# A change to a kernel

A Trainium2 kernel in raw Bass. Each change is traced through the code before it is run; then its result is given, and at the end why.

## The inputs

From the reference program:

~~~python
D_MODEL = 1024
BATCH = 1
SEQ = 512
DEPTH = 2
GRID_W = 64
CTX_LEN = 256
N_MIXERS = 2
N_GLA_LAYERS = (DEPTH + 1) // 2
N_MLA_LAYERS = DEPTH // 2
EPS = 1e-6
GLA_HEADS = 4
GLA_DK = D_MODEL // 2 // GLA_HEADS
GLA_DV = D_MODEL // GLA_HEADS
GLA_GATE_RANK = 16
GLA_GATE_NORMALIZER = 16.0
GLA_CHUNK = 64
GLA_IN = 2 * GLA_HEADS * GLA_DK + 2 * GLA_HEADS * GLA_DV
MLA_HEADS = 8
MLA_NOPE = 128
MLA_ROPE = 64
MLA_QK = MLA_NOPE + MLA_ROPE
MLA_V = 128
MLA_Q_RANK = 384
MLA_KV_RANK = 256
MLA_DOWN = MLA_Q_RANK + MLA_KV_RANK + MLA_ROPE
ROPE_THETA = 10000.0
ROPE_FREQS = MLA_ROPE // 4
Q_BLOCK = 128
D_FF = 2816
CONV_W = 3
HEAD_DIM = 64
SWA_Q_HEADS = 8
SWA_KV_HEADS = 2
WINDOW = 128
BLOCK = 128
DIFF_HEADS = 4
DIFF_QK_DIM = 64
DIFF_V_DIM = 2 * DIFF_QK_DIM
D_FF_2 = ((8 * D_MODEL // 3 + 127) // 128) * 128
CONV_WIDTH = 3
NEG = -1e30
SWA_Q = SWA_Q_HEADS * HEAD_DIM
SWA_KV = SWA_KV_HEADS * HEAD_DIM
DIFF_Q = DIFF_HEADS * 2 * DIFF_QK_DIM
DIFF_V = DIFF_HEADS * DIFF_V_DIM
def setup_inputs(seed=0):
    out = dict(first_inputs(seed))
    for name, value in second_inputs(seed + 1).items():
        if name != "x":
            out[name + "_2"] = value
    return out
def setup_inputs(seed=0):
    import zlib
    import numpy as np
    out = dict(_drawn_inputs(seed))
    spreads = {}
    factors = {'gla_gate_b': 4.126,
     'gla_out_norm': 4.358,
     'mla_q_lora_norm': 8.0,
     'mla_kv_lora_norm': 3.168,
     'mla_q_norm': 8.0,
     'mla_k_norm': 8.0,
     'ffn_conv_b': 3.029,
     'qn_a_2': 8.0,
     'kn_a_2': 8.0,
     'sink_2': 8.0,
     'qn_b_2': 5.516,
     'kn_b_2': 5.922,
     'lk2_2': 4.175,
     'subln_2': 3.916,
     'g_ffn_2': 3.25,
     'conv_b_2': 4.673}
    for name, (base, spread) in spreads.items():
        noise = np.random.default_rng([zlib.crc32(name.encode()), seed]).standard_normal(out[name].shape)
        drawn = base * np.exp(spread * noise) if base else spread * noise
        out[name] = __import__('jax').numpy.asarray(drawn.astype(out[name].dtype))
    for name, factor in factors.items():
        out[name] = (out[name] * factor).astype(out[name].dtype)
    return out
~~~

## The kernel

This version passes the check below. Parts that the changes do not touch are left out, as marked.

~~~python
from contextlib import ExitStack
import numpy as np
import concourse.bass as bass
from concourse import mybir
F32 = mybir.dt.float32
F32R = mybir.dt.float32r
I32 = mybir.dt.int32
ALU = mybir.AluOpType
ACT = mybir.ActivationFunctionType
AX = mybir.AxisListType
P = 128
D = 1024
# ... lines 13 to 74 left out
def wait(eng, point):
    if point is not None:
# ... lines 77 to 202 left out
def build(nc, A, out):
    ctx = ExitStack()
    with ctx:
# ... lines 206 to 249 left out
        def pieces(segs):
            return ((0, HALF), (HALF, HALF)) if segs is ALL else ((0, NX),)
        def width(segs):
            return NT if segs is ALL else NX
        def lin_at(t, segs, slots, upper=0):
            if segs is ALL:
# ... lines 256 to 329 left out
        BAND = 9
        def band_step(n):
            return 2 * (n - BAND) if BAND <= n < 18 else None
# ... lines 333 to 379 left out
        def _(pe):
# ... lines 381 to 383 left out
            def linear(n, segs, hi, lo, free, slots, ready=None, between=None, upper=0):
# ... lines 385 to 390 left out
                for k in range(n_k):
                    if ready is not None:
# ... lines 393 to 401 left out
                    if between is not None:
# ... lines 403 to 407 left out
            def norm_sum(segs):
                dst = pair(C.n["lin_done"] % 4) if segs is ALL else PS[:, 4, :]
# ... lines 410 to 577 left out
            class Tail:
                def __init__(self):
                    self.n, self.rots, self.nrot = 0, [], 0
                def stage2(self, spec, behind):
# ... lines 582 to 586 left out
                    if spec["kind"] == "norm":
                        if spec["segs"] is ALL:
# ... lines 589 to 595 left out
                    if spec.get("rope") is not None:
# ... lines 597 to 605 left out
            def pipeline(specs, lin):
                tail = Tail()
                for n in range(len(specs) + 3):
# ... lines 609 to 612 left out
                    if n >= 3 and specs[n - 3].get("rope") is not None:
# ... lines 614 to 696 left out
            for l in range(2):
# ... lines 698 to 720 left out
                def rotation(n, latest):
                    if n < 0 or specs[n].get("rope") is None:
# ... lines 723 to 769 left out
                def between(n):
                    p = band_step(n)
                    def at(k):
                        if n == 0 and k == 3:
                            sums()
                        if p is not None:
# ... lines 776 to 782 left out
                        if n and k == (3 if p is None else 5):
                            tail(n - 1)
                        if p is not None:
# ... lines 786 to 855 left out
        def _(act):
# ... lines 857 to 871 left out
            def ahead():
                t = C.n["lin_done"]
                C.n["lin_done"] += 1
                split_to(t + 2)
                return t
            def norm(segs, shift, dim=D):
# ... lines 878 to 880 left out
                inverse_root(T[:, 2, 0:nt], pair(t % 4) if segs is ALL else PS[:, 4, :], dim, "rs_made")
                for k in range(DT):
                    act.wait_ge(*C.next("t_made"))
                    for s in segs:
                        step(r_(k * nt + s[0], seg_n(s)), T[:, (0, 1, 3)[k % 3], s[0]:s[1]], ACT.Identity,
                             "h_hi" if s is segs[-1] else "act_own", bias=shift(k, s))
# ... lines 887 to 892 left out
            def residual(segs, squares, gain=None):
                nt, added = width(segs), C.n["sq_added"]
                for m in range(8):
                    ahead()
# ... lines 897 to 899 left out
                    if gain is not None:
# ... lines 901 to 908 left out
            def ffn_up(kind, l, half, segs):
                nt = width(segs)
                for i in range(FH):
                    raw = kind == 2
                    for part in range(2):
                        t = ahead()
# ... lines 915 to 946 left out
            def mod_shift(l, kind):
                base = l * 96 + (0 if kind == 0 else 24) * 2
                return lambda k, s: MOD[:, base + 2 * k + (0 if s is SEG_X else 1):base + 2 * k + (0 if s is SEG_X else 1) + 1]
# ... lines 950 to 952 left out
            for m in range(25):
                t = ahead()
# ... lines 955 to 1023 left out
            def pipeline(specs, slots):
                for n in range(len(specs) + 1):
                    if n < len(specs):
                        par, sp_ = n % 2, specs[n]
                        t = ahead()
# ... lines 1029 to 1036 left out
                    if n >= 1:
                        par, sp_ = (n - 1) % 2, specs[n - 1]
                        C.n["tail_sum"] += 1
                        if sp_["kind"] == "norm":
                            act.wait_ge(*C.at("tail_sum"))
                            nt = width(sp_["segs"])
                            src = pair(2 + par) if sp_["segs"] is ALL else PS[:, 4 + 2 * par, :]
# ... lines 1044 to 1050 left out
            def latent(m):
# ... lines 1052 to 1054 left out
                if dst is not None:
# ... lines 1056 to 1058 left out
            for m in range(6):
                t = ahead()
                act.wait_ge(*C.at("lin_done"))
                segs = ONLY_X if m < 3 else ALL
                base = LC0 + (m * NX if m < 3 else 3 * NX + (m - 3) * NT)
                step(f_(base, width(segs)), lin_at(t, segs, 2), ACT.Copy, "free_a")
                if m == 2:
                    squares(0)
                if m == 3:
                    latent(0)
                if m == 4:
                    squares(1)
            latent(1)
            squares(2)
            latent(2)
            pipeline(mla_specs(QN0, QR0, MK0, MV0), 2)
            SC = float(192) ** -0.5
            def exps(n):
                b = n % 2
                act.wait_ge(*C.next("nm_made"))
                step(E1[n % 4], flat(2 + b), ACT.Exp, "e_made", scale=SC,
                     bias=ST[:, 16 * b + 1:16 * b + 2], accum_out=ST[:, 16 * b + 2:16 * b + 3])
            def turned(n):
                act.wait_ge(*C.next("tp_done"))
                step(PT1[:, :, n % 4 * P:(n % 4 + 1) * P], flat(0).rearrange("p (t q) -> p t q", q=P), ACT.Copy, "pt_made")
            def outputs(h):
                act.wait_ge(*C.next("pv_done"))
                step(r_(h * NX, NX), PS[:, 2 + h % 2, :], ACT.Copy, "y_hi")
            exps(0)
            exps(1)
            for n in range(32):
                if n + 2 < 32:
                    exps(n + 2)
                if n and n % 4 == 0:
                    outputs(n // 4 - 1)
                turned(n)
            outputs(7)
            residual(ONLY_X, True)
            ffn(1, 1, ONLY_X, mod_shift(1, 1), gain=lambda m: v_("g_attn", m))
            specs = second_specs(QA0, KA0, VA0, QB0, KB0, VB0)
            SC = 0.125
            for l in range(2):
                factor()
                act.wait_ge(*C.next("lam_sum"))
                step(LAM[:, 0:2], PS[:, 5, 0:2], ACT.Exp, "lam_exp")
                ahead()
                tails, summed = C.n["tail_made"], C.n["tail_sum"]
                def squared(n):
                    act.wait_ge(*C.next("raw_scaled"))
                    if n >= 2:
                        act.wait_ge(sems["tail_sum"], summed + n - 1)
                    step(T[:, n % 2, 0:NX], T[:, 2 + n % 2, 0:NX], ACT.Square if specs[n]["kind"] == "norm" else ACT.Copy, "free_a")
                def tail_root(n):
                    if specs[n]["kind"] != "norm":
                        return
                    act.wait_ge(sems["tail_sum"], summed + n + 1)
                    if n >= 2:
                        act.wait_ge(sems["tail_made"], tails + n - 1)
                    inverse_root(T[:, 4 + n % 2, 0:NX], PS[:, 0, :], 64, "tail_rs")
                def exps(n):
                    if n >= 16:
                        return
                    q, w = n % 4, window(n % 4)[1] * P
                    act.wait_ge(*C.next("nm_made"))
                    for hf in range(2):
                        e = f_(E2 + q * 1024 + hf * w, w)
                        step(e, e, ACT.Exp, "act_own", scale=SC, bias=ST[:, 16 * q + 4 + hf:16 * q + 5 + hf],
                             accum_out=ST[:, 16 * q + 8 + hf:16 * q + 9 + hf])
                    step(ST[:, 16 * q + 10:16 * q + 12], ST[:, 16 * q + 6:16 * q + 8], ACT.Exp, "e_made")
                def turned(n):
                    if not 0 <= n < 16:
                        return
                    w = window(n % 4)[1] * P
                    act.wait_ge(*C.next("tp_done"))
                    step(f_(PT2 + n % 2 * 1024, 2 * w).rearrange("p (h k) -> p h k", h=2), PS[:, 6:8, 0:w], ACT.Copy, "pt_made")
                def outputs(j):
                    act.wait_ge(*C.next("pv_done", 4))
                    step(r_(j * NX, NX), PS[:, 2, :], ACT.Copy, "y_hi")
                for n in range(1, 18):
                    squared(n - 1)
# ... lines 1139 to 1149 stand in the diff
                squared(17)
                outputs(3)
                C.n["tail_made"] += 18
                C.n["tail_sum"] += 18
                def exps(n):
                    q = n % 4
                    act.wait_ge(*C.next("nm_made"))
                    for c in range(2):
                        step(f_(E2 + q * 1024 + c * NX, NX), PS[:, 4 + 2 * (n % 2) + c, :], ACT.Exp,
                             "e_made" if c else "act_own", scale=SC, bias=ST[:, 16 * q + 4 + c:16 * q + 5 + c],
                             accum_out=ST[:, 16 * q + 8 + c:16 * q + 9 + c])
                def turned(n):
                    act.wait_ge(*C.next("tp_done"))
                    step(PTB[:, :, n % 4 * P:(n % 4 + 1) * P], PS[:, 0, :].rearrange("p (t q) -> p t q", q=P),
                         ACT.Copy, "pt_made")
                def taken():
                    act.wait_ge(*C.next("pv_done"))
                    step(T[:, 0, 0:NX], PS[:, 2, :], ACT.Copy, "act_own")
                    step(T[:, 1, 0:NX], PS[:, 2, :], ACT.Square, "od_made")
                def rooted():
                    act.wait_ge(*C.next("sum_done"))
                    inverse_root(T[:, 2, 0:NX], PS[:, 2, :], P, "sub_rs")
                def outputs(j):
                    act.wait_ge(*C.next("t_made"))
                    step(r_(j * NX + 4 * NX, NX), T[:, 3, 0:NX], ACT.Copy, "y_hi")
                exps(0)
                exps(1)
                for n in range(16):
                    if n % 2 == 0:
                        ahead()
                        C.n["free_v"] += 1
                    turned(n)
                    if n + 2 < 16:
                        exps(n + 2)
                    if n and n % 4 == 0:
                        taken()
                    if n > 4 and n % 4 == 1:
                        rooted()
                    if n > 4 and n % 4 == 2:
                        outputs(n // 4 - 1)
                taken()
                rooted()
                outputs(3)
                residual(ONLY_X, True, lambda m: v_("g_ffn", l * 8 + m))
                ffn(2, l, ONLY_X, None, last=l == 1, gain=None if l else lambda m: v_("g_attn", 8 + m))
        @block.vector
        def _(dve):
            C = Counts(sems)
            def step(op, signal, *args, after=None, **kw):
                wait(dve, after or C.before_last())
                op(*args, **kw).then_inc(*C.out(signal))
            tt, stt, ts, cp = dve.tensor_tensor, dve.scalar_tensor_tensor, dve.tensor_scalar, dve.tensor_copy
            def split_to(last):
                while C.n["w_lo"] <= min(last, N_TILES - 1):
                    t = C.n["w_lo"]
                    dve.wait_ge(sems["w_hi"], t + 1)
                    step(tt, "w_lo", w_lo(t), raw(t), w_hi(t).bitcast(F32), ALU.subtract)
            def ahead():
                t = C.n["lin_done"]
                C.n["lin_done"] += 1
                split_to(t + 2)
                return t
            def norm(segs, gain, shift):
                t, nt = C.n["lin_done"], width(segs)
                wait(dve, C.at("dve_own"))
                dve.wait_ge(*C.next("rs_made"))
                def scaled(k):
                    for s in segs:
                        step(stt, "t_made" if s is segs[-1] else "dve_own", T[:, (0, 1, 3)[k % 3], s[0]:s[1]], X[:, k, s[0]:s[1]],
                             gain(k, s), T[:, 2, s[0]:s[1]], ALU.mult, ALU.mult)
                scaled(0)
                for k in range(DT):
                    if k + 1 < DT:
                        scaled(k + 1)
                    dve.wait_ge(*C.next("h_hi"))
                    for s in segs:
                        step(stt, "h_done" if s is segs[-1] else "dve_own", r_(8 * nt + k * nt + s[0], seg_n(s)),
                             T[:, (0, 1, 3)[k % 3], s[0]:s[1]], shift(k, s), r_(k * nt + s[0], seg_n(s)).bitcast(F32),
                             ALU.add, ALU.subtract)
                    if k == 3:
# ... lines 1230 to 1239 left out
            def residual(segs, gate, squares, upper=0, gain=None):
                nt = width(segs)
                for m in range(8):
                    t = ahead()
                    dve.wait_ge(*C.at("lin_done"))
                    for s in segs:
                        x = X[:, m, s[0]:s[1]]
                        step(stt, "free_v" if s is segs[-1] else "dve_own", x, lin_at(t, segs, 4, upper)[:, s[0]:s[1]], gate(m, s), x,
# ... lines 1248 to 1250 left out
                    if gain is not None and m:
# ... lines 1252 to 1254 left out
                if gain is not None:
                    raw_low(7, gain)
            def conv(kind, l, half, i, part, segs, src):
# ... lines 1258 to 1263 left out
                for s, mark in zip(segs, marks):
                    n = seg_n(s)
                    u, b = T[:, part, s[0]:s[1]], src[:, s[0]:s[1]]
                    step(stt, "free_v" if s is segs[-1] else "dve_own", u[:, 0:n - 1], b[:, 1:n],
                         conv_col(kind, l, 2, part, half, i), u[:, 0:n - 1], ALU.mult, ALU.add, after=mark)
            def ffn_up(kind, l, half, segs):
                nt = width(segs)
                for i in range(FH):
                    raw = kind == 2
                    for part in range(2):
                        t = ahead()
# ... lines 1275 to 1328 left out
            def mod_gain(l, kd):
                def g(k, s):
                    a = ((l * 2 + kd) * 2 + (0 if s is SEG_X else 1)) * 8 + k
                    return GAIN[:, a:a + 1]
                return g
            def mod_col(l, tile):
                def g(m, s):
                    a = 2 * m + (l * 96 + 2 * tile + (0 if s is SEG_X else 1))
# ... lines 1337 to 1341 left out
            for t in range(25):
                ahead()
# ... lines 1344 to 1454 left out
            def pipeline(specs):
                n_rot = 0
                for n in range(len(specs) + 3):
                    if n < len(specs):
                        ahead()
# ... lines 1460 to 1471 left out
                    if n >= 3 and specs[n - 3].get("rope") is not None:
# ... lines 1473 to 1498 left out
            for m in range(6):
                ahead()
# ... lines 1501 to 1516 left out
            def probs(n):
                b = n % 2
                dve.wait_ge(*C.next("e_made"))
                step(dve.reciprocal, "dve_own", ST[:, 16 * b + 3:16 * b + 4], ST[:, 16 * b + 2:16 * b + 3])
                step(ts, "p_made", E1[n % 4], E1[n % 4], ST[:, 16 * b + 3:16 * b + 4], None, ALU.mult, after=C.at("dve_own"))
            def low(h):
                dve.wait_ge(*C.next("y_hi"))
                step(tt, "y_done", r_(8 * NX + h * NX, NX), PS[:, 2 + h % 2, :], r_(h * NX, NX).bitcast(F32), ALU.subtract)
            C.n["sc_done"] = 3 * GH
            negated_max(0)
            negated_max(1)
            for n in range(32):
                probs(n)
                if n + 2 < 32:
                    negated_max(n + 2)
                if n > 4 and n % 4 == 1:
                    low(n // 4 - 1)
            low(7)
            residual(ONLY_X, mod_col(1, 16), True, 4)
            ffn(1, 1, ONLY_X, mod_gain(1, 1), mod_col(1, 24), mod_col(1, 40), next_gain=lambda m: v_("g_attn", m))
            specs = second_specs(QA0, KA0, VA0, QB0, KB0, VB0)
            one = lambda m, s: G1S[:, 0:1]
            dve.wait_ge(*C.next("pc_dma", 16))
            for l in range(2):
                for c in range(2):
                    step(tt, "lam_in" if c else "dve_own", ST[:, 32 + c:33 + c], v_(f"lq{c + 1}", l), v_(f"lk{c + 1}", l), ALU.mult)
                t0 = ahead()
                dve.wait_ge(*C.next("rs_made"))
                dve.wait_ge(*C.next("lam_exp"))
                step(tt, "dve_own", LAM[:, 2:3], LAM[:, 1:2], LAM[:, 0:1], ALU.subtract)
                step(tt, "dve_own", LAM[:, 3:4], LAM[:, 2:3], CF[:, C_LAM + l:C_LAM + l + 1], ALU.add, after=C.at("dve_own"))
                step(tt, "dve_own", LAM[:, 4:5], v_("subln", l), CF[:, C_LAM + 2 + l:C_LAM + 3 + l], ALU.mult)
                SC = 0.125
                def stats(n):
                    q = n % 4
                    lo_k, w = window(q)
                    w *= P
                    return f_(E2 + q * 1024, 2 * w).rearrange("p (h k) -> p h k", h=2), 16 * q, w, PC_MASK + (lo_k - q + 1) * P
                def maxima(n):
                    e, s, w, m = stats(n)
                    sink = SINK[:, l * 8 + 2 * (n // 4):l * 8 + 2 * (n // 4) + 2]
                    dve.wait_ge(*C.next("sc_done"))
                    step(tt, "dve_own", e, PS[:, 4:6, 0:w],
                         CP[:, m:m + w].rearrange("p (h k) -> p h k", h=1).broadcast_to([P, 2, w]), ALU.add)
                    step(dve.reduce_max, "dve_own", ST[:, s:s + 2], e, AX.X, after=C.at("dve_own"))
                    step(stt, "dve_own", ST[:, s + 2:s + 4], ST[:, s:s + 2], SC, sink, ALU.mult, ALU.max, after=C.at("dve_own"))
                    known = C.at("dve_own")
                    step(ts, "dve_own", ST[:, s + 4:s + 6], ST[:, s + 2:s + 4], -1.0, None, ALU.mult, after=known)
                    step(tt, "nm_made", ST[:, s + 6:s + 8], sink, ST[:, s + 2:s + 4], ALU.subtract)
                def probs(n):
                    e, s, w, _ = stats(n)
                    dve.wait_ge(*C.next("e_made"))
                    step(tt, "dve_own", ST[:, s + 12:s + 14], ST[:, s + 8:s + 10], ST[:, s + 10:s + 12], ALU.add)
                    step(dve.reciprocal, "dve_own", ST[:, s + 12:s + 14], ST[:, s + 12:s + 14], after=C.at("dve_own"))
                    step(tt, "p_made", SHARE[n % 2], CF[:, C_ID:C_ID + P].rearrange("p (o q) -> p o q", o=1).broadcast_to([P, 2, P]),
                         ST[:, s + 12:s + 14].rearrange("p (h o) -> p h o", o=1).broadcast_to([P, 2, P]), ALU.mult, after=C.at("dve_own"))
                def low(j):
                    dve.wait_ge(*C.next("y_hi"))
                    step(tt, "y_done", r_(j * NX + 8 * NX, NX), PS[:, 2, :], r_(j * NX, NX).bitcast(F32), ALU.subtract)
                tails, normed = C.n["tail_sum"], C.n["tail_rs"]
                def scaled(n):
                    dve.wait_ge(sems["lin_done"], t0 + n + 1)
                    step(tt, "raw_scaled", halves(T[:, 2 + n % 2, 0:NX]), halves(lin_at(t0 + n, ONLY_X, 2, t0)), RS, ALU.mult,
                         after=C.at("tail_made") if n >= 2 else None)
                def tail(n):
                    s_ = specs[n]
                    if s_["kind"] == "norm":
                        dve.wait_ge(*C.next("tail_rs"))
                        step(stt, "tail_made", f_(s_["dst"], NX), T[:, 2 + n % 2, 0:NX], v_(s_["gain"], l), T[:, 4 + n % 2, 0:NX],
                             ALU.mult, ALU.mult)
                    else:
                        dve.wait_ge(sems["tail_sum"], tails + n + 1)
                        rows = AF[:, s_["dst"]:s_["dst"] + 4 * s_["pitch"]].rearrange("p (t v) -> p t v", v=s_["pitch"])[:, :, 0:P]
                        step(cp, "tail_made", rows, PS[:, 0, :].rearrange("p (t v) -> p t v", v=P))
                for n in range(1, 19):
                    p = band_step(n)
                    scaled(n - 1)
                    if p:
                        probs(p - 1)
                    if p is not None and p < 16:
# ... lines 1597 to 1608 stand in the diff
                        tail(n - 1)
                    if p is not None and p + 1 < 16:
                        maxima(p + 1)
                low(3)
                C.n["tail_sum"] += 18
                def maxima(n):
                    b, s = n % 2, 16 * (n % 4)
                    dve.wait_ge(*C.next("sc_done"))
                    step(dve.reduce_max, "dve_own", ST[:, s:s + 2], PS[:, 4 + 2 * b:6 + 2 * b, :], AX.X)
                    step(ts, "nm_made", ST[:, s + 4:s + 6], ST[:, s:s + 2], -SC, None, ALU.mult, after=C.at("dve_own"))
                def probs(n):
                    s = 16 * (n % 4)
                    e = [f_(E2 + n % 4 * 1024 + c * NX, NX) for c in range(2)]
                    dve.wait_ge(*C.next("e_made"))
                    step(dve.reciprocal, "dve_own", ST[:, s + 12:s + 14], ST[:, s + 8:s + 10])
                    known = C.at("dve_own")
                    step(ts, "dve_own", e[0], e[0], ST[:, s + 12:s + 13], None, ALU.mult, after=known)
                    step(tt, "dve_own", ST[:, s + 14:s + 15], ST[:, s + 13:s + 14], LAM[:, 3:4], ALU.mult)
                    step(stt, "p_made", e[0], e[1], ST[:, s + 14:s + 15], e[0], ALU.mult, ALU.add, after=C.at("dve_own"))
                def scaled_out():
                    dve.wait_ge(*C.next("sub_rs"))
                    step(stt, "t_made", T[:, 3, 0:NX], T[:, 0, 0:NX], LAM[:, 4:5], T[:, 2, 0:NX], ALU.mult, ALU.mult, after=C.at("y_done"))
                def low(j):
                    dve.wait_ge(*C.next("y_hi"))
                    step(tt, "y_done", r_(j * NX + 12 * NX, NX), T[:, 3, 0:NX], r_(j * NX + 4 * NX, NX).bitcast(F32), ALU.subtract)
                maxima(0)
                maxima(1)
                for n in range(16):
                    probs(n)
                    if n + 2 < 16:
                        maxima(n + 2)
                    if n % 2 == 0:
                        t = ahead()
                        dve.wait_ge(*C.at("lin_done"))
                        x = X[:, n // 2, 0:NX]
                        step(tt, "free_v", x, lin_at(t, ONLY_X, 2, t0), x, ALU.add)
                    if n > 4 and n % 4 == 2:
                        scaled_out()
                    if n > 4 and n % 4 == 3:
                        low(n // 4 - 1)
                scaled_out()
                low(3)
                residual(ONLY_X, one, True, 4, lambda m: v_("g_ffn", l * 8 + m))
                ffn(2, l, ONLY_X, None, None, one, last=l == 1, next_gain=None if l else lambda m: v_("g_attn", 8 + m))
INPUTS = ("x c ctx c_ctx w_ada b_ada norm_mix norm_ffn gla_w_in gla_gate_w1 gla_gate_w2 gla_gate_b gla_out_norm "
          "gla_w_out mla_w_down mla_q_lora_norm mla_kv_lora_norm mla_w_uq mla_w_ukv mla_q_norm mla_k_norm mla_w_out "
          "ffn_w_up ffn_conv_w ffn_conv_b ffn_w_down g_attn_2 w_in_2 qn_a_2 kn_a_2 sink_2 qn_b_2 kn_b_2 lq1_2 lk1_2 "
          "lq2_2 lk2_2 subln_2 w_out_2 g_ffn_2 w_up_2 conv_w_2 conv_b_2 w_down_2").split()
def kernel(**inputs):
    import concourse.bacc as bacc
    from concourse.bass_utils import run_bass_kernel_spmd
    nc = bacc.Bacc("TRN2", target_bir_lowering=False, num_devices=1, dynamic_dma_scratch_size=1024)
    given = laid_out({n: np.asarray(inputs[n]) for n in INPUTS})
    arrays, A = {}, {}
    for n, a in given.items():
        arrays[f"in_{n}"] = a
        A[n] = nc.dram_tensor(f"in_{n}", a.shape, F32, kind="ExternalInput").ap()
    out = nc.dram_tensor("out", (P, DT * NX), F32, kind="ExternalOutput").ap()
    build(nc, A, out)
    r = run_bass_kernel_spmd(nc, [arrays], core_ids=[0])
    return np.ascontiguousarray(r.results[0]["out"].reshape(P, DT, NX).transpose(2, 1, 0)).reshape(1, NX, D)
~~~

## The check

Each version is built for the chip and then run in the instruction-level simulator with its race detector on. The run must end, and the outputs must be finite and agree with the reference within bounds. A version can fail by a data race, a semaphore race, a deadlock, NaN or inf, wrong values, a read of memory that it has not written, or a refusal by the build. The simulator fills memory that was never written with NaN and refuses most reads of bytes that still belong to an earlier tile. The race detector takes semaphore waits and drains, with what follows from them, as order. Queue order serves between TensorE's matmuls and transposes, except in the row-tile case below; on another engine it does not order a compute instruction's write after an earlier compute instruction's read, whatever the distance. It also counts as data races, when nothing orders them, two engines on one PSUM bank and 32-partition quadrant, reads included; two matmuls from different row tiles of one tiling mode into one bank and quadrant; and two Pool instructions in which different Q7 cores both read or both write the same 16 partitions, the cores being counted from each operand's start partition. A wait on an engine's compute instruction covers its earlier compute instructions. Most reads of SBUF or PSUM bytes last written under another tensor's name are refused, padding included.

## Change 1, to the kernel above

~~~diff
--- before.py
+++ after.py
@@ -1139,11 +1139,13 @@
                     p = band_step(n)
                     if p is not None and p >= 6 and p % 4 == 2:
                         outputs((p - 6) // 4)
+                    if p is None:
+                        tail_root(n - 1)
                     ahead()
                     if p is not None:
                         turned(p - 1)
                         exps(p)
-                    tail_root(n - 1)
+                        tail_root(n - 1)
                     if p is not None:
                         turned(p)
                         exps(p + 1)
@@ -1597,12 +1599,14 @@
                         maxima(p)
                     if p is not None and p >= 6 and p % 4 == 2:
                         low((p - 6) // 4)
-                    if n < 18:
+                    if n < 18 and p is not None:
                         ahead()
                     if n >= 2 and (specs[n - 2]["kind"] == "norm" or n < BAND + 1):
                         tail(n - 2)
                     if n >= 4 and specs[n - 4].get("rope") is not None:
                         rotate(specs[n - 4]["rope"], PS[:, 0, :])
+                    if p is None:
+                        ahead()
                     if p is not None and p < 16:
                         probs(p)
                     if n >= BAND and specs[n - 1]["kind"] != "norm":
~~~

### Trace

1. Hunks in diff order.
 - Hunk 1a, ScalarE loop `for n in range(1, 18)`: for `p is None`, `tail_root(n - 1)` moves before `ahead()`. It touches PS bank 0, `T[:, 4 + n % 2]`, `tail_sum`, `tail_made`, `tail_rs`, and the order relative to `w_hi`.
 - Hunk 1b: the other `tail_root(n - 1)` is indented under `p is not None`, at the same place.
 - Hunk 2a, VectorE loop `for n in range(1, 19)`: `if n < 18: ahead()` becomes `if n < 18 and p is not None`.
 - Hunk 2b: a new `if p is None: ahead()` after `tail(n - 2)` and `rotate`. It touches `C.n["lin_done"]`, `w_lo` and a wait on `w_hi`.

2. Values of p. `band_step` returns `2 * (n - BAND) if BAND <= n < 18 else None` with `BAND = 9`. So n = 1..8 gives None, 9 gives 0, 17 gives 16, and 18 gives None. ScalarE's loop stops at 17, while VectorE's reaches 18.

3. ScalarE, n = 1..8: can `tail_root` before `ahead()` starve TensorE? Let t0 be the first tile; the `ahead()` before the loop splits to t0+2.
 - At n = 1, `tail_root(0)` waits `summed + 1`. `between` on TensorE runs `tail(n - 1)` at `k == 3` of linear 1, which needs tile t0+1, already split.
 - At n = 8, `tail_root(7)` needs linear 8, tile t0+8; the n = 7 `ahead()` reached t0+9.
 The two-tile lead covers it on the printed lines.

4. ScalarE neighbours: `squared(n - 1)` writes `T[:, (n-1) % 2]`, and now stands next to `inverse_root(T[:, 4 + (n-1) % 2], PS[:, 0, :], ...)`. The T slots differ (0/1 against 4/5), and the `w_hi` writes that follow go elsewhere. No pair of adjacent accesses shares bytes; the body of `inverse_root` is left out. For n = 9..17 hunk 1b leaves the order unchanged.

5. VectorE, n = 2..8: `tail(n - 2)` now precedes `ahead()`. At n = 8 it waits for `tail_rs` of spec 6, which ScalarE makes at its n = 7 from a sum inside linear 7. Tile t0+7 needs `w_lo`, and VectorE's n = 7 `ahead()` split to t0+9. The wait can be met. The waits of `rotate` are left out.

6. VectorE trip count. Before: `t0 = ahead()` plus n = 1..17, that is 18 calls. After: n = 1..8 from hunk 2b, n = 9..17 from hunk 2a, and n = 18 from hunk 2b, because p is None there. That makes 19. Does the extra call at n = 18 do any work?
 - At n = 17, `ahead()` has t = t0+17 and splits to t0+19, so `C.n["w_lo"]` is t0+20.
 - At n = 18, t = t0+18 and `split_to(t0+20)` takes one more trip of `while C.n["w_lo"] <= min(last, N_TILES - 1)`. In layer 0 many weight tiles follow (the output projection, `ffn(2, ...)`, layer 1), so the cap does not stop it.
 - It issues `dve.wait_ge(sems["w_hi"], t + 1)` with threshold t0+21.

7. Who makes `w_hi` number t0+21? ScalarE's `ahead()` also calls `split_to(t + 2)`. Its last call in the loop, at n = 17, reaches tile t0+19, giving count t0+20. Its next `ahead()` is in the second loop, `if n % 2 == 0: ahead()` at n = 0. Before that stand `squared(17)`, `outputs(3)`, and then `exps(0)` and `exps(1)`. The body of ScalarE's `split_to` is left out, but its calls through `ahead()` in these two loops are printed.

8. Can the second `exps(0)` pass? It does `act.wait_ge(*C.next("nm_made"))`. The first part consumed 16 of these (`exps` returns for n >= 16), so this needs the 17th. VectorE makes that in the second `maxima(0)`, after its n = 18 trip and `low(3)`. VectorE is held inside n = 18 at `w_hi >= t0+21`. ScalarE is held at `nm_made`, before the split that would raise `w_hi`. Each waits for the other, whatever TensorE does.

9. Later effect, were it passed: VectorE's `lin_done` count would run one ahead. In `x = X[:, n // 2, 0:NX]`, its wait and `lin_at(t, ONLY_X, 2, t0)` would then name the next tile and the other slot. This comes after the stall.

10. Weighing: the n = 1..8 reordering closes on the two-tile lead. The extra `ahead()` at n = 18 produces a circular wait between VectorE (`w_hi`) and ScalarE (`nm_made`) on every schedule in layer 0. It precedes the wrong-slot reads of step 9. The forecast is a deadlock.

Verdict before the run: it deadlocks (chance of passing: 3 in 100).

### Result

The version deadlocked.

~~~text
DeadlockException: Deadlock detected!
simulate(): machine quiescent with 13 timeline(s) still parked — deadlock:
  Core 0: ACT waits for DVE, DVE waits for ACT.
  Core 0: ACT is stuck at I-18972 (EventSemaphore, just before kernel.py:861): nm_made (Sem170) is 48 and must be >= 49. DVE I-24365 (TensorScalarPtr, kernel.py:1202) would add 1, but comes 8 instructions after I-24353, where DVE is stuck; 47 more instructions would add to it.
  Core 0: DVE is stuck at I-24353 (EventSemaphore, just before kernel.py:1202): w_hi (Sem115) is 215 and must be >= 216. ACT I-18983 (Activation, kernel.py:861) would add 1, but comes 7 instructions after I-18972, where ACT is stuck; 167 more instructions would add to it.
  Core 0: PL is stuck at I-26953 (EventSemaphore): barrier_Pool_Activation_PE_DVE_SP_gather (Sem96) is 0 and must be >= 4. ACT I-26944 (Drain, just after kernel.py:861) would add 1, but comes 1092 instructions after I-18972, where ACT is stuck; 3 more instructions would add to it.
  Core 0: PE is stuck at I-11055 (Matmult, kernel.py:808): e_made (Sem171) is 48 and must be >= 49. ACT I-18975 (Activation, kernel.py:861) would add 1, but comes 2 instructions after I-18972, where ACT is stuck; 47 more instructions would add to it.
  Core 0: SP is stuck at I-654 (DMACopy, kernel.py:345): lin_done (Sem117) is 213 and must be >= 214. PE I-11070 (Matmult, kernel.py:398) would add 1, but comes 12 instructions after I-11055, where PE is stuck; 169 more instructions would add to it.
~~~

## Trying a fix

Steps 6 to 8 found this fault: VectorE's new `if p is None: ahead()` also runs at n = 18, where `p` is None. That call is DVE's park on w_hi 215 of 216, while ACT sits at nm_made 48 of 49. The repair must keep the call within n < 18.

~~~diff
--- before.py
+++ after.py
@@ -1606,5 +1606,5 @@
                     if n >= 4 and specs[n - 4].get("rope") is not None:
                         rotate(specs[n - 4]["rope"], PS[:, 0, :])
-                    if p is None:
+                    if n < 18 and p is None:
                         ahead()
                     if p is not None and p < 16:
~~~

VectorE again makes 18 calls counting `t0 = ahead()`, so its last split in the loop reaches t0+19, as ScalarE's does, and `lin_done` names the right tile afterwards. The moved calls at n = 1 to 8 keep the two-tile lead that steps 3 and 5 count. What remains is the order of `tail` and `rotate` before the split, whose left-out waits could hide a second fault; that is a small risk. Chance of passing: 90 in 100.

The patched version passed the check.

The run confirms that keeping the added call within n < 18 ends the deadlock, and that the order of `tail` and `rotate` before the split passes for n = 1..8; the patched version was not run on a chip. The patch cures the fault and keeps both moves of the change, giving up only the surplus call at n = 18. Moving ScalarE's first `ahead()` of the second loop before the second `exps(0)` would break this cycle but leave VectorE's tile count one ahead. VectorE's `ahead()` at n = 0 of the second loop would then wait for a `w_hi` count of t0+22. ScalarE would supply it only at n = 2, behind `exps(3)`, whose `nm_made` comes from VectorE's `maxima(3)` at n = 1, so the two engines would block each other again. That move was not run.

## Why change 1 failed

The rule comes from the code: two in-order streams each wait for an increment that stands later in the other. Before the change, the plain `if n < 18:` kept VectorE's drain trip free of a split, so its highest threshold in the loop equalled the count that ScalarE's loop supplies. A chip would very likely hang too (not run); the Trainium skill's page on debugging hangs names unsatisfiable semaphore waits as a usual cause.

The trace in hindsight. Steps 6 to 8 decided it: the 19th `ahead()`, the threshold against the count supplied, and the wait for the layer's 17th `nm_made`; they hold.

The second fault, in step 9, is absent from the patched version, since the count of 18 is restored; its wrong reads were not run. The pass keeps the reordering of both engines for n = 1..8, so it settles steps 3 and 5 for the check, including `rotate`, whose waits are left out. Step 4 left the body of `inverse_root` open, and step 7 relied on call sites because ScalarE's `split_to` body is left out; the message's 215 agrees with that count.

To carry over. When a call that advances an engine's tile count moves under a new condition, list every trip on which the condition holds, the final drain trip included, and compare the number of calls and the highest threshold with the engine that supplies the semaphore.
